# Even and odd mixer blocks followed by two hybrid attention layers

A Trainium2 kernel in raw Bass, and a series of changes to it. Each change is traced through the code, then its result is given.

Five engines run their own instruction streams, ordered only by counting semaphores, through an even block, an odd block and a two-pass loop of hybrid layers. Projections stream weight quads: SP loads `raw`, Activation rounds it to `w_hi`, Pool forms the remainder `w_lo`, and Tensor multiplies hi and lo parts into two alternating pairs of PSUM banks, `k.acc[c % 2]`, which are reused when `acc_free` has counted the readers. Activations are transposed through `k.tb`, split by Activation into a hi part and by Vector into a lo part, and reported by `t_hi_ready` and `t_lo_ready`. Most working tensors are regions placed over one shared stretch of SBUF, so their lifetimes follow the semaphore chain. Semaphores are not reset between loop passes; thresholds add a multiple of the loop index instead.

## The inputs

The reference program's inputs, by name, type and shape:

~~~text
x: float32 [1, 256, 2048]
mem: float32 [1, 256, 2048]
mem_norm_g: float32 [2048]
e_ln_g: float32 [1, 2048]
e_w_in: float32 [1, 2048, 7192]
e_w_mem_kv: float32 [1, 2048, 1024]
e_w_out: float32 [1, 2048, 2048]
na_q_norm: float32 [1, 128]
na_k_norm: float32 [1, 128]
na_rpb: float32 [1, 6, 15, 31]
dn_conv_w: float32 [1, 5, 2304]
dn_a_log: float32 [1, 2, 6]
dn_dt_bias: float32 [1, 2, 6]
dn_out_norm: float32 [1, 128]
e_mem_q_norm: float32 [1, 128]
e_mem_k_norm: float32 [1, 128]
o_ln_g: float32 [1, 2048]
o_w_in: float32 [1, 2048, 7168]
o_w_mem_kv: float32 [1, 2048, 1024]
o_w_out: float32 [1, 2048, 2048]
df_q_norm: float32 [1, 128]
df_k_norm: float32 [1, 128]
df_lambda: float32 [1, 4, 128]
df_subln: float32 [1, 256]
o_mem_q_norm: float32 [1, 128]
o_mem_k_norm: float32 [1, 128]
positions_2: int32 [1, 256]
norm_g_2: float32 [2, 2048]
w_in_2: float32 [2, 2048, 14416]
mla_cq_norm_2: float32 [2, 512]
mla_ckv_norm_2: float32 [2, 512]
mla_w_uq_2: float32 [2, 512, 1536]
mla_w_ukv_2: float32 [2, 512, 2048]
mla_q_norm_2: float32 [2, 192]
mla_k_norm_2: float32 [2, 192]
sgu_v_norm_2: float32 [2, 1024]
sgu_w_s_2: float32 [2, 8, 128, 128]
sgu_b_s_2: float32 [2, 8, 128]
gla_w_a2_2: float32 [2, 16, 512]
gla_b_a_2: float32 [2, 512]
gla_o_norm_2: float32 [2, 256]
w_branch_2: float32 [2, 3, 1024, 2048]
w_out_2: float32 [2, 2048, 2048]
~~~

## The kernel

This version passes the check below. Parts that the changes do not touch are left out, as marked.

~~~python
import math
from contextlib import ExitStack
import numpy as np
import concourse.bass as bass
from concourse import mybir
F32 = mybir.dt.float32
F32R = mybir.dt.float32r
BF16 = mybir.dt.bfloat16
I32 = mybir.dt.int32
ACT = mybir.ActivationFunctionType
ALU = mybir.AluOpType
AX = mybir.AxisListType.X
P128 = 128
D = 2048
SEQ = 256
TILES = SEQ // P128
KT = D // P128
CW = 512
EPS = 1e-6
HD = 128
SCALE = HD ** -0.5
NEG = -1e30
NA_H, DN_H, MEM_H, DF_H = 6, 6, 4, 6
GRID_W, NA_WIN_W, NA_WIN_H = 64, 16, 8
DN_C = 64
TAPS = 5
E_NAQ, E_NAK, E_NAV, E_NAG = 0, 6, 12, 18
E_DNQ, E_DNK, E_DNV, E_DNG = 24, 30, 36, 42
E_MQ, E_MG = 48, 52
BA = 4 * DN_H
BA_COL = 6144
O_Q, O_K, O_V, O_G, O_MQ, O_MG = 0, 12, 24, 36, 48, 52
LAM_INIT = 0.8 - 0.6 * math.exp(-0.3)
H_IN = 14416
MLA_H, MLA_R, MLA_QK = 8, 64, 192
MLA_SCALE = MLA_QK ** -0.5
GLA_H = 4
GLA_TAU = 16.0
ROPE_THETA = 10000.0
SLOTS = 4
def layout(parts):
    at, out = 0, {}
    for name, width in parts:
        out[name] = (at, width)
        at += width
    return out, at
FIRST_SMALL, FIRST_W = layout([
# ... lines 48 to 52 left out
HYB_SMALL, HYB_W = layout([
# ... lines 54 to 56 left out
CONSTS, CONST_W = layout([
# ... lines 58 to 60 left out
MASKS, MASK_W = layout([
# ... lines 62 to 69 left out
    def put(name, a):
        o, w = CONSTS[name]
        f[:, o:o + w] = np.asarray(a, np.float32).reshape(128, w)
# ... lines 73 to 90 left out
    def mask(name, a):
        o, w = MASKS[name]
        m[:, o:o + w] = np.asarray(a, np.float32).reshape(128, w)
    mask("incl_f", same & (r <= c))
    mask("incl_b", same & (r >= c))
    mask("strict_f", same & (r < c))
    mask("strict_b", same & (r > c))
    def level(s):
        return (r // (2 * s) == c // (2 * s)) & (r % (2 * s) < s) & (c % (2 * s) >= s)
    mask("up", np.stack([level(1 << n) for n in range(7)], axis=1))
    mask("down", np.stack([level(1 << n).T for n in range(6)], axis=1))
    mask("eye", r == c)
    mask("tril_t", r <= c)
    return f, m
class Core:
    def __init__(self, nc, ctx):
        self.nc, self.ctx = nc, ctx
    def sem(self, name):
        s = self.ctx.enter_context(self.nc.semaphore(name))
        self.__dict__[name] = s
        return s
def wait(e, sem, value, per=0):
    if isinstance(per, int):
        if value + per > 0:
            e.wait_ge(sem, value + per)
    else:
        e.wait_ge(sem, per + value)
def settle(k, e):
    e.wait_ge(k.first_ready, 1)
def place_memory(k, nc, slab):
    base = 0
    at = [slab]
    def take(name, shape, dt, offset=None):
        size = int(np.prod(shape[1:])) * (2 if dt == BF16 else 4)
        if offset is None:
            offset = at[0]
            at[0] += (size + 31) // 32 * 32
        t = nc.alloc_sbuf_tensor_at(name, list(shape), dt, offset=offset)
        k.__dict__[name] = t
        return t
    take("raw", [128, SLOTS, 4, CW], F32)
    take("w_hi", [128, 2, 4, CW], F32R)
    take("w_lo", [128, 2, 4, CW], F32R)
    take("x_hi", [128, KT, SEQ], F32R)
    take("x_lo", [128, KT, SEQ], F32R)
    small = at[0]
    take("first_small", [128, FIRST_W], F32, small)
    take("hyb_small", [128, HYB_W], F32, small)
    at[0] += (max(FIRST_W, HYB_W) * 4 + 31) // 32 * 32
    take("consts", [128, CONST_W], F32)
    take("masks", [128, MASK_W], BF16)
    take("stat", [128, 256], F32)
    take("rope2", [128, 2, 2, 32], F32)
    take("pos_int", [128, TILES], I32)
# ... lines 145 to 149 left out
    def region(name, word, shape, dt=F32):
        assert word * 4 + int(np.prod(shape[1:])) * 4 <= k.u_words * 4, (name, word, shape, k.u_words)
        return take(name, shape, dt, u + word * 4)
    region("P", 0, [128, 56, TILES, 128])
    region("ba_cols", 14336, [128, TILES, BA])
    region("mkv", 14384, [128, 8, TILES, 128])
    region("X", 0, [128, TILES, D])
    region("H", 4096, [128, TILES, D])
    region("okv", 8192, [128, 8, TILES, 128])
    region("mask_f32", 8192, [128, MASK_W])
    region("qkT", 16432, [128, 4, 128])
    region("prob", 16944, [128, 2, TILES, SEQ])
    region("pT", 17968, [128, 4, 128])
    region("prob_rows", 16944, [128, 12, 128])
    region("nabias", 18480, [128, TILES, SEQ])
    region("Z", 0, [128, 24, TILES, 128])
    region("cqkv", 6144, [128, 8, TILES, 128])
    region("cT_hi", 2048, [128, 2, 4, SEQ], F32R)
    region("cT_lo", 4096, [128, 2, 4, SEQ], F32R)
    region("mq", 8192, [128, MLA_H, TILES, MLA_QK])
    region("mk", 11264, [128, MLA_H, TILES, MLA_QK])
    region("mv", 14336, [128, MLA_H, TILES, 128])
    region("krope", 18480, [128, TILES, MLA_R])
    region("sq192", 16944, [128, 8, MLA_QK])
    region("rT", 18480 + 128, [64, 4, 128])
    region("suv", 8192, [128, 16, TILES, 128])
    k.su, k.sv = k.suv[:, 0:8, :, :], k.suv[:, 8:16, :, :]
    region("wsT", 6144, [128, 8, 128])
    region("sq2048", 16432, [128, 8, TILES, 128])
    region("gqkv", 12288, [128, 16, TILES, 128])
    region("g_ar", 7168, [128, TILES, 16])
    region("g_arT", 7424, [16, SEQ])
    region("g_wa", 7680, [16, GLA_H * 128])
    region("g_S", 6144, [128, GLA_H, 256])
    for n, name in enumerate(["g_B", "g_qT", "g_kT", "g_M"]):
        region(name, 8192 + 1024 * n, [128, 1024])
    region("g_E", 16432, [128, 1024])
    region("g_AT", 17456, [128, 1024])
    region("g_qd", 18480, [128, GLA_H, 128])
    region("g_O", 8192, [128, GLA_H, TILES, 256])
    region("g_sq", 10240, [128, GLA_H, TILES, 256])
    region("yT_hi", 6144, [128, 24, SEQ], F32R)
    region("yT_lo", 12288, [128, 24, SEQ], F32R)
    region("merged", 0, [128, 16, TILES, 128])
    region("gate", 4096, [128, 2, TILES, CW])
    dn_memory(k, region)
def block_group(t, blk, n):
    return t[:, blk:blk + n]
def sp_quad(k, sp, a, m, src, width):
    wait(sp, k.lo_ready, a - SLOTS + 1, 4 * m)
    sp.dma_start(k.raw[:, a % SLOTS, :, :width], src).then_inc(k.raw_loaded[a % SLOTS], 16)
def act_quad(k, act, a, m, width):
    wait(act, k.raw_loaded[a % SLOTS], 16 * (a // SLOTS + 1), 16 * m)
    wait(act, k.quad_used, a - 1, 4 * m)
    act.activation(k.w_hi[:, a % 2, :, :width], k.raw[:, a % SLOTS, :, :width],
                   ACT.Copy).then_inc(k.hi_ready, 1)
def pool_quad(k, pool, a, m, width):
    wait(pool, k.hi_ready, a + 1, 4 * m)
    pool.tensor_tensor(k.w_lo[:, a % 2, :, :width], k.raw[:, a % SLOTS, :, :width],
                       k.w_hi[:, a % 2, :, :width].bitcast(F32), ALU.subtract).then_inc(k.lo_ready, 1)
def pe_quad(k, pe, a, m, c, cm, x_hi, x_lo, kt0, width, first, last):
    wait(pe, k.lo_ready, a + 1, 4 * m)
    if first:
        wait(pe, k.acc_free, c - 1, 2 * cm)
    for kk in range(4):
        kt = kt0 + kk
        for t in range(TILES):
            out = k.acc[c % 2][t][:, :width]
            tok = slice(t * 128, t * 128 + 128)
            wh, wl = k.w_hi[:, a % 2, kk, :width], k.w_lo[:, a % 2, kk, :width]
            pe.matmul(out, x_hi[:, kt, tok], wh, start=first and kk == 0, stop=False)
            pe.matmul(out, x_hi[:, kt, tok], wl, start=False, stop=False)
            mm = pe.matmul(out, x_lo[:, kt, tok], wh, start=False, stop=last and kk == 3)
    mm.then_inc(k.quad_used, 1)
    return mm
class Seg:
    def __init__(self, name, w, kq, col, n, width=CW):
        self.name, self.w, self.kq, self.col, self.n, self.width = name, w, kq, col, n, width
        self.unroll = {4: 2, 3: 2, 1: 4}[kq]
# ... lines 229 to 247 left out
def sp_seg(k, sp, s, w, qm=0):
    wq = w.rearrange("(j kk p) n -> p j kk n", kk=4, p=128)
    def body(i, a, m, c, cm):
        for j in range(s.kq):
            sp_quad(k, sp, a + j, m, wq[:, j, :, bass.ds(i * s.width + s.col, s.width)], s.width)
    walk(sp, s, body, qm)
def act_seg(k, act, s, qm=0):
    def body(i, a, m, c, cm):
        for j in range(s.kq):
            act_quad(k, act, a + j, m, s.width)
    walk(act, s, body, qm)
def pool_seg(k, pool, s, qm=0):
    def body(i, a, m, c, cm):
        for j in range(s.kq):
            pool_quad(k, pool, a + j, m, s.width)
    walk(pool, s, body, qm)
def pe_seg(k, pe, s, x_hi, x_lo, qm=0, cm=0, kt0=0):
    def body(i, a, m, c, cmi):
        for j in range(s.kq):
            mm = pe_quad(k, pe, a + j, m, c, cmi, x_hi, x_lo, kt0 + 4 * j, s.width, j == 0, j == s.kq - 1)
    walk(pe, s, body, qm, cm)
def dve_store_seg(k, dve, s, out, qm=0, cm=0):
    def body(i, a, m, c, cmi):
        wait(dve, k.quad_used, a + s.kq, 4 * m)
        for t in range(TILES):
            dst = out(i, t)
# ... lines 274 to 276 left out
            ins = dve.tensor_copy(dst, src)
        ins.then_inc(k.acc_free, 1)
    walk(dve, s, body, qm, cm)
def pe_transpose(k, pe, src, n_kt, ga, gm, call, callm=0):
    wait(pe, k.tsrc_ready, call + 1, callm)
    for g in range(n_kt // 2):
        wait(pe, k.t_lo_ready, ga + g - 1, 2 * gm)
        for j in range(2):
            for t in range(TILES):
                mm = pe.transpose(k.tb[(ga + g) % 2][:, (2 * j + t) * 128:(2 * j + t + 1) * 128],
                                  src(2 * g + j, t), k.ident)
        mm.then_inc(k.t_ready, 1)
def act_transpose(k, act, hi, n_kt, gain, ga, gm):
    for g in range(n_kt // 2):
        wait(act, k.t_ready, ga + g + 1, 2 * gm)
        for j in range(2):
            kt = 2 * g + j
            src = k.tb[(ga + g) % 2][:, j * 256:j * 256 + 256]
            ins = act.activation(hi[:, kt, :], src, ACT.Copy,
                                 scale=1.0 if gain is None else gain[:, kt:kt + 1])
        ins.then_inc(k.t_hi_ready, 1)
def dve_transpose(k, dve, hi, lo, n_kt, gain, ga, gm):
    for g in range(n_kt // 2):
        wait(dve, k.t_hi_ready, ga + g + 1, 2 * gm)
        for j in range(2):
            kt = 2 * g + j
            src = k.tb[(ga + g) % 2][:, j * 256:j * 256 + 256]
            if gain is None:
                ins = dve.tensor_tensor(lo[:, kt, :], src, hi[:, kt, :].bitcast(F32), ALU.subtract)
            else:
                ins = dve.scalar_tensor_tensor(lo[:, kt, :], src, gain[:, kt:kt + 1],
                                               hi[:, kt, :].bitcast(F32), ALU.mult, ALU.subtract)
        ins.then_inc(k.t_lo_ready, 1)
def act_rstd(k, act, out, ss, width):
    act.activation(out, ss, ACT.Ln, scale=1.0 / width, bias=k.eps)
    act.drain()
    return act.activation(out, out, ACT.Exp, scale=-0.5)
def act_ln(k, act):
    for t in range(TILES):
        act.activation(k.H[:, t, :], k.X[:, t, :], ACT.Square, accum_out=k.stat[:, t:t + 1])
    act.drain()
    act_rstd(k, act, k.stat[:, 2:4], k.stat[:, 0:2], D).then_inc(k.ln_rstd, 1)
def dve_ln(k, dve, n, m=0):
    wait(dve, k.ln_rstd, n + 1, m)
    for t in range(TILES):
        ins = dve.tensor_scalar(k.H[:, t, :], k.X[:, t, :], k.stat[:, 2 + t:3 + t], None, ALU.mult)
    ins.then_inc(k.tsrc_ready, 1)
def ln_tile(k):
    return lambda kt, t: k.H[:, t, kt * 128:kt * 128 + 128]
def spread(col, d):
    return col.unsqueeze(2).broadcast_to([col.shape[0], col.shape[1], d])
def spread_rows(row, n):
    return row.unsqueeze(1).broadcast_to([row.shape[0], n, row.shape[1]])
# ... lines 330 to 338 left out
def act_norm(k, act, r, col, width, n, m=0):
    wait(act, k.ss_ready, n + 1, m)
    s = k.stat[:, col:col + r]
    act_rstd(k, act, s, s, width).then_inc(k.rs_ready, 1)
def rows128(blocks):
    return blocks.rearrange("p b t d -> p (b t) d")
def pe_att_qk(k, pe, u, m, q, kk):
    wait(pe, k.at_in, u + 1, m)
    for j, blk in enumerate((q, kk)):
        for t in range(TILES):
            mm = pe.transpose(k.tb[0][:, (2 * j + t) * 128:(2 * j + t + 1) * 128], blk[:, t, :], k.ident)
    mm.then_inc(k.at_qk, 1)
def pe_att_scores(k, pe, u, m):
    wait(pe, k.at_qkT, u + 1, m)
    for t in range(TILES):
        mm = pe.matmul(k.tb[1][:, t * 256:t * 256 + 256], k.qkT[:, t, :],
                       k.qkT[:, 2:4, :].rearrange("p b d -> p (b d)"), start=True, stop=True)
    mm.then_inc(k.at_s, 1)
# ... lines 357 to 371 left out
def dve_att_qkT(k, dve, u, m, gain):
    wait(dve, k.at_qk, u + 1, m)
    ps = k.tb[0].rearrange("p (b d) -> p b d", d=128)
    if gain is None:
        ins = dve.tensor_copy(k.qkT[:, :, :], ps)
    else:
# ... lines 378 to 380 left out
def dve_att_scores(k, dve, u, m, prob, scale, bias=None, mask=None, col=8):
    wait(dve, k.at_s, u + 1, m)
    ps = k.tb[1].rearrange("p (t s) -> p t s", t=2)
    if bias is None:
        dve.tensor_scalar(prob, ps, scale, None, ALU.mult)
    else:
# ... lines 387 to 400 left out
def act_att_pT(k, act, n, m):
    wait(act, k.at_pT, n + 1, m)
    act.activation(k.pT[:, :, :].rearrange("p b d -> p (b d)"), k.tb[2][:, :], ACT.Copy).then_inc(k.at_pT_sb, 1)
# ... lines 404 to 411 left out
DN_RUNS = [(d, b, t) for d in range(2) for b in range(2) for t in ((0, 1) if d == 0 else (1, 0))]
LEVELS = 6
# ... lines 414 to 432 left out
def dn_conv_groups():
    return [(w, g) for w in range(3) for g in range(3)]
# ... lines 435 to 530 left out
def heads3(bank):
    return bank[:, 0:384].rearrange("p (h d) -> p h d", d=128)
# ... lines 533 to 657 left out
def gate_rows(k, blk, n):
    return rows128(k.P[:, blk:blk + n, :, :])
def act_silu_first(k, act, which, parts):
    wait(act, k.proj_in, which + 1)
    for blk, n in parts:
        ins = act.activation(gate_rows(k, blk, n), gate_rows(k, blk, n), ACT.Silu)
    ins.then_inc(k.silu_done, 1)
    act.preload_act_table_set(TABLES)
def v_first(k, blk):
    return lambda kt: k.P[:, blk, kt, :]
# ... lines 668 to 693 left out
def qk_gain(k, dve, col, a, b):
    g = k.stat[:, col:col + 1]
    dve.scalar_tensor_tensor(g, k.fs(a), SCALE, k.fs(b), ALU.mult, ALU.mult)
# ... lines 697 to 715 left out
def y_even(kt):
    return E_NAG + kt if kt < 6 else E_DNG + kt - 6 if kt < 12 else E_MG + kt - 12
def y_odd(kt):
    return O_G + kt if kt < 12 else O_MG + kt - 12
def dve_residual(k, dve, s, qm=0, cm=0):
    def body(i, a, m, c, cmi):
        wait(dve, k.quad_used, a + s.kq, 4 * m)
        for t in range(TILES):
            x = k.X[:, t, bass.ds(i * CW, CW)]
            ins = dve.tensor_tensor(x, k.acc[c % 2][t][:, :], x, ALU.add)
        ins.then_inc(k.acc_free, 1)
    walk(dve, s, body, qm, cm)
    return None
# ... lines 729 to 735 left out
def even_pe(k, pe):
    pe_transpose(k, pe, ln_tile(k), KT, 0, 0, 0)
    wait(pe, k.t_lo_ready, 8)
    pe_seg(k, pe, k.seg["e_kv"], k.x_hi, k.x_lo)
    pe_seg(k, pe, k.seg["o_kv"], k.x_hi, k.x_lo)
    pe_transpose(k, pe, ln_tile(k), KT, 8, 0, 1)
    wait(pe, k.t_lo_ready, 16)
    for name in ("e_p0", "e_p1", "e_p2"):
        pe_seg(k, pe, k.seg[name], k.x_hi, k.x_lo)
# ... lines 745 to 749 left out
    pe_transpose(k, pe, lambda kt, t: k.P[:, y_even(kt), t, :], KT, 16, 0, 2)
    wait(pe, k.t_lo_ready, 24)
    pe_seg(k, pe, k.seg["e_out"], k.x_hi, k.x_lo)
def act_load_x(k, act, groups, src, per=0):
    wait(act, k.t_lo_ready, groups, per)
    act.dma_start(k.X[:, :, :], src).then_inc(k.x_loaded, 16)
def even_act(k, act):
    act.wait_ge(k.x_loaded, 16)
    act.wait_ge(k.first_ready, 1)
    act_ln(k, act)
    wait(act, k.tsrc_ready, 1)
    act.dma_start(k.X[:, :, :], k.x_dram).then_inc(k.x_loaded, 16)
    act_transpose(k, act, k.x_hi, KT, k.fs("mem_g"), 0, 0)
    act_seg(k, act, k.seg["e_kv"])
    act_seg(k, act, k.seg["o_kv"])
    act.wait_ge(k.x_loaded, 32)
    wait(act, k.t_ready, 8)
    act_ln(k, act)
    act_transpose(k, act, k.x_hi, KT, k.fs("e_ln"), 8, 0)
# ... lines 769 to 786 left out
def even_dve(k, dve):
    dve.wait_ge(k.x_loaded, 16)
    dve_ln(k, dve, 0)
    dve_transpose(k, dve, k.x_hi, k.x_lo, KT, k.fs("mem_g"), 0, 0)
# ... lines 791 to 793 left out
    dve.drain().then_inc(k.okv_in, 1)
    dve.wait_ge(k.x_loaded, 32)
    dve_ln(k, dve, 1)
    dve_transpose(k, dve, k.x_hi, k.x_lo, KT, k.fs("e_ln"), 8, 0)
# ... lines 798 to 821 left out
    dve.drain()
    dve.tensor_tensor(gate_rows(k, E_DNG, 6), gate_rows(k, E_DNG, 6), o, ALU.mult).then_inc(k.tsrc_ready, 1)
    dve_transpose(k, dve, k.x_hi, k.x_lo, KT, None, 16, 0)
    dve.wait_ge(k.x_loaded, 48)
    dve_residual(k, dve, k.seg["e_out"])
    dve.drain().then_inc(k.x_done, 1)
def rope_tables(k, blocks):
    def table(name):
        return k.cs(name).rearrange("p (t d) -> p t d", t=2).unsqueeze(1).broadcast_to([128, blocks, TILES, 64])
    return table("cos"), table("sin")
# ... lines 832 to 886 left out
def odd_sp(k, sp):
    sp_seg(k, sp, k.seg["o_p"], k.o_w_in)
    sp_seg(k, sp, k.seg["o_out"], k.o_w_out)
def odd_pe(k, pe):
    pe_transpose(k, pe, ln_tile(k), KT, 24, 0, 3)
    wait(pe, k.t_lo_ready, 32)
    pe_seg(k, pe, k.seg["o_p"], k.x_hi, k.x_lo)
    df_units(k, pe, "pe")
    mem_units(k, pe, "pe", OM_U0, OM_OUT0, None)
    pe_transpose(k, pe, lambda kt, t: k.P[:, y_odd(kt), t, :], KT, 32, 0, 4)
    wait(pe, k.t_lo_ready, 40)
    pe_seg(k, pe, k.seg["o_out"], k.x_hi, k.x_lo)
def act_store_x(k, act, n, m=0):
    wait(act, k.x_done, n + 1, m)
    act.dma_start(k.out_rows, k.X[:, :, :]).then_inc(k.x_stored, 16)
    act_ln(k, act)
# ... lines 903 to 919 left out
def odd_dve(k, dve):
# ... lines 921 to 961 left out
    dve.scalar_tensor_tensor(g, gate_rows(k, O_Q, 12), 1.0 - LAM_INIT, g, ALU.mult, ALU.mult)\
       .then_inc(k.tsrc_ready, 1)
    dve_transpose(k, dve, k.x_hi, k.x_lo, KT, None, 32, 0)
    dve.wait_ge(k.x_loaded, 64)
    dve_residual(k, dve, k.seg["o_out"])
    dve.drain().then_inc(k.x_done, 1)
H_QUADS, H_CHUNKS, H_GROUPS, H_CALLS, H_NORMS = 168, 54, 32, 7, 7
# ... lines 969 to 971 left out
ROUND = 12582912.0
# ... lines 973 to 996 left out
def act_positions(k, act):
    wait(act, k.angles, 1)
    act.activation(k.rope2[:, :, :, :], k.rope2[:, :, :, :], ACT.Sin).then_inc(k.rope_ready, 1)
def sumsq(dve, x, sq, out):
    dve.tensor_tensor(sq, x, x, ALU.mult)
    dve.drain()
    return dve.tensor_reduce(out, sq, mybir.AxisListType.XY, ALU.add)
def hyb_seg(k, name):
    return k.seg[name]
# ... lines 1006 to 1026 left out
H_GATE = 8272
MERGE_QUADS = 18
def merge_chunks(s):
    for j in range(2):
        for b in range(3):
            n = 3 * j + b
            yield j, b, s.q0 + 6 * n, s.c0 + 2 * n
# ... lines 1034 to 1084 left out
def dve_mla(k, dve, l):
    for h in range(MLA_H):
        u, n, um = H_UNIT0 + h, H_OUT0 + h, l * MLA_H
        wait(dve, k.at_qk, u + 1, um)
        dve.tensor_copy(k.qkT[:, :, :], k.tb[0].rearrange("p (b d) -> p b d", d=128))
        dve.tensor_copy(k.rT[:, :, :], k.tb[1][0:64, :].rearrange("p (b d) -> p b d", d=128)).then_inc(k.at_qkT, 1)
        wait(dve, k.at_s, u + 1, um)
        p, ps = k.prob[:, 0, :, :], k.tb[2].rearrange("p (t s) -> p t s", t=2)
        dve.scalar_tensor_tensor(p[:, 0, 0:128], ps[:, 0, 0:128], MLA_SCALE, k.cs("causal"), ALU.mult, ALU.add)
        dve.tensor_scalar(p[:, 1, 0:128], ps[:, 1, 0:128], MLA_SCALE, None, ALU.mult)
        dve.scalar_tensor_tensor(p[:, 1, 128:256], ps[:, 1, 128:256], MLA_SCALE, k.cs("causal"), ALU.mult, ALU.add)
        dve.drain()
        for t in range(TILES):
            dve.tensor_reduce(k.stat[:, 8 + t:9 + t], p[:, t, 0:128 * (t + 1)], AX, ALU.max)
        dve.drain()
        dve.tensor_scalar(k.stat[:, 8:10], k.stat[:, 8:10], -1.0, None, ALU.mult).then_inc(k.at_max, 1)
        dve_att_out(k, dve, n, um, k.Z[:, h, :, :])
def dve_mla_norm(k, dve, l, x, gain, n):
    cos, sin = (k.rope2[:, c, :, :].unsqueeze(1).broadcast_to([128, 4, TILES, 32]) for c in range(2))
    for half in range(2):
        xh = x[:, 4 * half:4 * half + 4, :, :]
        r = xh.rearrange("p h t d -> p (h t) d")
        dve_norm(k, dve, r, k.sq192[:, :, :], 200, MLA_QK, n + half, l * H_NORMS)
        dve.tensor_tensor(r, r, spread_rows(k.hs(gain), 8), ALU.mult)
        dve.drain()
        tmp = k.sq192[:, 0:4, 0:128].rearrange("p a (x t d) -> p x a t d", x=2, t=2)
        dve_rope(dve, xh[:, :, :, 128:160], xh[:, :, :, 160:192], cos, sin, tmp[:, 0], tmp[:, 1])
def pe_sgu(k, pe, l):
    wait(pe, k.sg_in, 1, l)
    for g in range(8):
        mm = pe.matmul(k.tb[g // 2][:, (g % 2) * 256:(g % 2) * 256 + 256], k.wsT[:, g, :],
                       k.sv[:, g, :, :].rearrange("p t d -> p (t d)"), start=True, stop=True)
    mm.then_inc(k.sg_mix, 1)
def dve_sgu(k, dve, l):
    wait(dve, k.gelu_done, 1, l)
    for t in range(TILES):
        ins = sumsq(dve, k.sv[:, :, t, :].unsqueeze(1), k.sq2048[:, :, t, :].unsqueeze(1), k.stat[:, 200 + t:201 + t])
    ins.then_inc(k.ss_ready, 1)
    wait(dve, k.rs_ready, H_NORM0 + 6, l * H_NORMS)
    for t in range(TILES):
        dve.scalar_tensor_tensor(k.sv[:, :, t, :], k.sv[:, :, t, :], k.stat[:, 200 + t:201 + t],
                                 k.hs("sgu_v").rearrange("p (b d) -> p b d", d=128), ALU.mult, ALU.mult)
    wait(dve, k.ws_loaded, 16, l * 16)
# ... lines 1128 to 1130 left out
    for g in range(8):
        ps = k.tb[g // 2][:, (g % 2) * 256:(g % 2) * 256 + 256].rearrange("p (t d) -> p t d", t=2)
        dve.scalar_tensor_tensor(k.su[:, g, :, :], ps, k.hs("bs")[:, g:g + 1], k.su[:, g, :, :], ALU.add, ALU.mult)
    dve.drain()
    z = rows128(k.Z[:, 8:16, :, :])
    dve.tensor_tensor(z, z, rows128(k.su[:, :, :, :]), ALU.mult)
def segs(x):
    return x[:, :].rearrange("p (s d) -> p s d", d=128)
# ... lines 1139 to 1205 left out
def dve_gla(k, dve, l):
# ... lines 1207 to 1209 left out
    for h in range(GLA_H):
        dve.tensor_scalar(z[:, h, :], k.tb[1 + h // 2][:, (h % 2) * 256:(h % 2) * 256 + 256],
                          k.hs("ba")[:, h:h + 1], None, ALU.add)
    dve.drain().then_inc(k.gl_z_sb, 1)
    dve.scalar_tensor_tensor(e, k.g_B[:, :], -1.0, k.g_B[:, :], ALU.mult, ALU.min).then_inc(k.gl_abs, 1)
    wait(dve, k.gl_ln, 1, l)
    dve.scalar_tensor_tensor(e, k.g_B[:, :], 0.0, e, ALU.min, ALU.subtract)
    dve.drain()
    dve.tensor_scalar(e, e, 1.0 / GLA_TAU, None, ALU.mult)
    dve.drain()
    for s in range(8):
        dve.tensor_tensor_scan(segs(k.g_B)[:, s, :], k.cs("ones"), segs(k.g_E)[:, s, :], 0.0, ALU.mult, ALU.add)
    dve.drain()
    b4 = k.g_B[:, :].rearrange("p (h t d) -> p h t d", h=GLA_H, t=2)
    e4 = k.g_E[:, :].rearrange("p (h t d) -> p h t d", h=GLA_H, t=2)
    dve.tensor_tensor(e4[:, :, 0, :], b4[:, :, 0, 127:128].broadcast_to([128, GLA_H, 128]), b4[:, :, 0, :], ALU.subtract)
    dve.tensor_copy(e4[:, :, 1, :], b4[:, :, 1, :])
    dve.drain().then_inc(k.gl_edge, 1)
    wait(dve, k.gl_edge_e, 1, l)
    wait(dve, k.gl_qkT_sb, 1, l)
    q4, k4 = (x[:, :].rearrange("p (h t d) -> p h t d", h=GLA_H, t=2) for x in (k.g_qT, k.g_kT))
    dve.tensor_tensor(k.g_qd[:, :, :], q4[:, :, 1, :], e4[:, :, 1, :], ALU.mult)
    dve.tensor_tensor(k.g_M[:, 0:512].rearrange("p (h d) -> p h d", h=4), k4[:, :, 0, :], e4[:, :, 0, :], ALU.mult)\
       .then_inc(k.gl_kd, 1)
    wait(dve, k.gl_S_sb, 1, l)
    settle(k, dve)
    dve.drain().then_inc(k.gl_m, 1)
    for level in range(1, 9):
        half = 1 << (level - 1)
        if level < 8:
            r, w = 1024 // (2 * half), 2 * half
            B, E, M, Q, K = (x[:, :].rearrange("p (r w) -> p r w", w=w) for x in (k.g_B, k.g_E, k.g_M, k.g_qT, k.g_kT))
            dve.tensor_tensor(E, B, B[:, :, half - 1:half].broadcast_to([128, r, w]), ALU.subtract)
            dve.drain()
            dve.scalar_tensor_tensor(k.g_E[:, :], k.g_E[:, :], -1.0, k.g_E[:, :], ALU.mult, ALU.min)\
               .then_inc(k.gl_d, 1)
        wait(dve, k.gl_a, level, l * 8)
        settle(k, dve)
        at, prev = segs(k.g_AT), level - 1
        mask = k.ms("eye") if prev == 0 else k.ms("up")[:, (prev - 1) * 128:prev * 128]
        for n in range(2):
            ps = k.tb[2 * (prev % 2) + n].rearrange("p (s d) -> p s d", d=128)
            if prev == 0:
                dve.tensor_tensor(at[:, 4 * n:4 * n + 4, :], ps, spread_rows(mask, 4), ALU.mult)
            else:
                dve.copy_predicated(at[:, 4 * n:4 * n + 4, :], spread_rows(mask.bitcast(mybir.dt.int16), 4), ps)
        if level < 8:
            wait(dve, k.gl_e, level, l * 7)
            dve.tensor_tensor(M[:, :, 0:half], K[:, :, 0:half], E[:, :, 0:half], ALU.mult)
            dve.tensor_tensor(M[:, :, half:w], Q[:, :, half:w], E[:, :, half:w], ALU.mult)
            dve.drain().then_inc(k.gl_m, 1)
    dve.drain().then_inc(k.gl_att, 1)
    wait(dve, k.gl_o, 1, l)
    for h in range(GLA_H):
        dve.tensor_copy(k.g_O[:, h, :, :], k.tb[h].rearrange("p (t d) -> p t d", t=2))
    dve.drain()
    o = k.g_O[:, :, :, :].rearrange("p h t d -> p (h t) d")
    dve_norm(k, dve, o, k.g_sq[:, :, :, :].rearrange("p h t d -> p (h t) d"), 200, 256, H_NORM0 + 6, l * H_NORMS)
    dve.tensor_tensor(o, o, spread_rows(k.hs("gla_o"), 8), ALU.mult)
    dve.drain()
    for t in range(TILES):
        z = k.Z[:, 16:24, t, :].rearrange("p (h b) d -> p h b d", b=2)
        ins = dve.tensor_tensor(z, z, k.g_O[:, :, t, :].rearrange("p h (b d) -> p h b d", b=2), ALU.mult)
    return ins
def hybrid_pe(k, pe, l):
    qm, cm, gm, cl = l * (H_QUADS // 4), l * (H_CHUNKS // 2), l * (H_GROUPS // 2), l * H_CALLS
    g, c = H_GROUP0, H_CALL0
    pe_transpose(k, pe, ln_tile(k), KT, g, gm, c, cl)
    wait(pe, k.t_lo_ready, g + 8, 2 * gm)
    for name in ("h_p0", "h_p1", "h_p2"):
        pe_seg(k, pe, k.seg[name], k.x_hi, k.x_lo, qm, cm)
    for j in range(2):
        pe_transpose(k, pe, lambda kt, t: k.cqkv[:, 4 * j + kt, t, :], 4, g + 8 + 2 * j, gm, c + 1 + j, cl)
    wait(pe, k.t_lo_ready, g + 12, 2 * gm)
    pe_seg(k, pe, k.seg["h_uq"], k.cT_hi[:, 0], k.cT_lo[:, 0], qm, cm)
    pe_seg(k, pe, k.seg["h_ukv"], k.cT_hi[:, 1], k.cT_lo[:, 1], qm, cm)
    pe_mla(k, pe, l)
    for name in ("h_p3", "h_p4", "h_p5", "h_p6", "h_p7"):
        pe_seg(k, pe, k.seg[name], k.x_hi, k.x_lo, qm, cm)
    pe_sgu(k, pe, l)
    pe_gla(k, pe, l)
    for b in range(3):
        pe_transpose(k, pe, lambda kt, t: k.Z[:, 8 * b + kt, t, :], 8, g + 12 + 4 * b, gm, c + 3 + b, cl)
    wait(pe, k.t_lo_ready, g + 24, 2 * gm)
    settle(k, pe)
    s = k.seg["h_merge"]
    with pe.Fori(0, 2) as i:
        for j, b, a, ch in merge_chunks(s):
            m, chm = i * (MERGE_QUADS // 2) + qm, i * 6 + cm
            for n in range(4):
                pe_quad(k, pe, a + n, m, ch, chm, k.x_hi, k.x_lo, 4 * n, CW, n == 0, n == 3)
            for n in range(2):
                pe_quad(k, pe, a + 4 + n, m, ch + 1, chm, k.yT_hi, k.yT_lo, 8 * b + 4 * n, CW, n == 0, n == 1)
    pe_transpose(k, pe, lambda kt, t: k.merged[:, kt, t, :], KT, g + 24, gm, c + 6, cl)
    wait(pe, k.t_lo_ready, g + 32, 2 * gm)
    settle(k, pe)
    pe_seg(k, pe, k.seg["h_out"], k.x_hi, k.x_lo, qm, cm)
def hybrid_act(k, act, l):
    qm, gm = l * (H_QUADS // 4), l * (H_GROUPS // 2)
    g = H_GROUP0
    wait(act, k.x_done, 2, l)
    act.dma_start(k.hyb_small[:, :], k.hyb_dram[l]).then_inc(k.hs_loaded, 16)
    act_store_x(k, act, 1, l)
    wait(act, k.hs_loaded, 16, l * 16)
    act_transpose(k, act, k.x_hi, KT, k.hs("ln"), g, gm)
    for name in ("h_p0", "h_p1", "h_p2"):
        act_seg(k, act, k.seg[name], qm)
    act_norm(k, act, 4, 200, 512, H_NORM0, l * H_NORMS)
    act_transpose(k, act, k.cT_hi[:, 0], 4, k.hs("cq"), g + 8, gm)
    act_transpose(k, act, k.cT_hi[:, 1], 4, k.hs("ckv"), g + 10, gm)
    act_seg(k, act, k.seg["h_uq"], qm)
    act_seg(k, act, k.seg["h_ukv"], qm)
    z = rows128(k.Z[:, 0:8, :, :])
    wait(act, k.za_in, 1, l)
    act.activation(z, z, ACT.Silu).then_inc(k.za_silu, 1)
    act.preload_act_table_set(TABLES)
    for n in range(4):
        act_norm(k, act, 8, 200, MLA_QK, H_NORM0 + 1 + n, l * H_NORMS)
    act_mla(k, act, l)
    act.dma_start(k.wsT[:, :, :], k.ws_dram[l]).then_inc(k.ws_loaded, 16)
    act.dma_start(k.g_wa[:, :], k.wa_dram[l]).then_inc(k.wa_loaded, 16)
    for name in ("h_p3", "h_p4", "h_p5", "h_p6", "h_p7"):
        act_seg(k, act, k.seg[name], qm)
    wait(act, k.p7_in, 1, l)
    for x in (k.su, k.sv):
        act.activation(rows128(x[:, :, :, :]), rows128(x[:, :, :, :]), ACT.Gelu_apprx_tanh)
    z = rows128(k.Z[:, 8:24, :, :])
    act.activation(z, z, ACT.Silu)
    act.drain().then_inc(k.gelu_done, 1)
    act.preload_act_table_set(TABLES)
    act_norm(k, act, 2, 200, 1024, H_NORM0 + 5, l * H_NORMS)
    act_gla(k, act, l)
    act_norm(k, act, 8, 200, 256, H_NORM0 + 6, l * H_NORMS)
    for b in range(3):
        act_transpose(k, act, k.yT_hi[:, 8 * b:8 * b + 8], 8, None, g + 12 + 4 * b, gm)
    s = k.seg["h_merge"]
    with act.Fori(0, 2) as i:
        for j, b, a, c in merge_chunks(s):
            m = i * (MERGE_QUADS // 2) + qm
            for n in range(6):
                act_quad(k, act, a + n, m, CW)
            n = 3 * j + b
            wait(act, k.quad_used, a + 4, 4 * m)
            per = i * 6 + l * 12
            wait(act, k.gate_free, n + 1, per)
            for t in range(TILES):
                ins = act.activation(k.gate[:, n % 2, t, :], k.acc[c % 2][t][:, :], ACT.Sigmoid)
            ins.then_inc(k.gate_ready, 1)
    act.preload_act_table_set(TABLES)
    act_transpose(k, act, k.x_hi, KT, None, g + 24, gm)
    act_load_x(k, act, g + 32, k.out_rows, 2 * gm)
    act_seg(k, act, k.seg["h_out"], qm)
def hybrid_dve(k, dve, l):
    qm, cm, gm = l * (H_QUADS // 4), l * (H_CHUNKS // 2), l * (H_GROUPS // 2)
    g = H_GROUP0
    dve_ln(k, dve, H_LN0, l)
    wait(dve, k.hs_loaded, 16, l * 16)
    dve_transpose(k, dve, k.x_hi, k.x_lo, KT, k.hs("ln"), g, gm)
    wait(dve, k.x_stored, 32, l * 16)
    dve_store_seg(k, dve, k.seg["h_p0"], lambda i, t: k.cqkv[:, 4 * i:4 * i + 4, t, :], qm, cm)
    dve_store_seg(k, dve, k.seg["h_p1"], lambda i, t: k.krope[:, t, :], qm, cm)
    dve_store_seg(k, dve, k.seg["h_p2"], lambda i, t: k.Z[:, 4 * i:4 * i + 4, t, :], qm, cm)
    dve.drain().then_inc(k.za_in, 1)
    for c in range(2):
        x = k.cqkv[:, 4 * c:4 * c + 4, :, :].rearrange("p b t d -> p t b d")
        sq = k.prob_rows[:, 0:8, :].rearrange("p (t b) d -> p t b d", t=2)
        ins = sumsq(dve, x, sq, k.stat[:, 200 + 2 * c:202 + 2 * c])
        if c == 0:
            dve.drain()
    ins.then_inc(k.ss_ready, 1)
    wait(dve, k.rs_ready, H_NORM0 + 1, l * H_NORMS)
    for c in range(2):
        for t in range(TILES):
            x = k.cqkv[:, 4 * c:4 * c + 4, t, :]
            dve.tensor_scalar(x, x, k.stat[:, 200 + 2 * c + t:201 + 2 * c + t], None, ALU.mult)
    dve.drain().then_inc(k.tsrc_ready, 2)
    dve_transpose(k, dve, k.cT_hi[:, 0], k.cT_lo[:, 0], 4, k.hs("cq"), g + 8, gm)
    dve_transpose(k, dve, k.cT_hi[:, 1], k.cT_lo[:, 1], 4, k.hs("ckv"), g + 10, gm)
    dve_store_seg(k, dve, k.seg["h_uq"], lambda i, t: k.mq[:, 2 * i:2 * i + 2, t, :], qm, cm)
    s = k.seg["h_ukv"]
    for i in range(s.n):
        wait(dve, k.quad_used, s.q0 + i + 1, 4 * qm)
        for t in range(TILES):
            ps = k.acc[(s.c0 + i) % 2][t][:, :].rearrange("p (h x d) -> p h x d", h=2, x=2)
            dve.tensor_copy(k.mk[:, 2 * i:2 * i + 2, t, 0:128], ps[:, :, 0, :])
            ins = dve.tensor_copy(k.mv[:, 2 * i:2 * i + 2, t, :], ps[:, :, 1, :])
        ins.then_inc(k.acc_free, 1)
    for t in range(TILES):
        dve.tensor_copy(k.mk[:, :, t, 128:192], spread_rows(k.krope[:, t, :], MLA_H))
    dve.drain()
    wait(dve, k.rope_ready, 1)
    dve_mla_norm(k, dve, l, k.mq, "q_g", H_NORM0 + 1)
    dve_mla_norm(k, dve, l, k.mk, "k_g", H_NORM0 + 3)
    wait(dve, k.za_silu, 1, l)
    settle(k, dve)
    dve.drain().then_inc(k.at_in, MLA_H)
    dve_mla(k, dve, l)
    dve.drain()
    dve_store_seg(k, dve, k.seg["h_p3"], lambda i, t: k.suv[:, bass.ds(4 * i, 4), t, :], qm, cm)
    dve_store_seg(k, dve, k.seg["h_p4"], lambda i, t: k.Z[:, 8 + 4 * i:12 + 4 * i, t, :], qm, cm)
    dve_store_seg(k, dve, k.seg["h_p5"], lambda i, t: k.gqkv[:, bass.ds(4 * i, 4), t, :], qm, cm)
    dve_store_seg(k, dve, k.seg["h_p6"], lambda i, t: k.g_ar[:, t, :], qm, cm)
    dve_store_seg(k, dve, k.seg["h_p7"], lambda i, t: k.Z[:, 16 + 4 * i:20 + 4 * i, t, :], qm, cm)
    dve.drain().then_inc(k.p7_in, 1)
    dve_sgu(k, dve, l)
    dve_gla(k, dve, l)
    dve.drain().then_inc(k.tsrc_ready, 3)
    for b in range(3):
        dve_transpose(k, dve, k.yT_hi[:, 8 * b:8 * b + 8], k.yT_lo[:, 8 * b:8 * b + 8], 8, None, g + 12 + 4 * b, gm)
    s = k.seg["h_merge"]
    with dve.Fori(0, 2) as i:
        for j, b, a, c in merge_chunks(s):
            n = 3 * j + b
            m = i * (MERGE_QUADS // 2) + qm
            wait(dve, k.gate_ready, n + 1, i * 6 + l * 12)
            dve.sem_inc(k.acc_free, 1)
            wait(dve, k.quad_used, a + 6, 4 * m)
            for t in range(TILES):
                gate = k.gate[:, n % 2, t, :].rearrange("p (b d) -> p b d", b=4)
                acc = k.acc[(c + 1) % 2][t][:, :].rearrange("p (b d) -> p b d", b=4)
                out = k.merged[:, bass.ds(i * 8 + 4 * j, 4), t, :]
                ins = dve.tensor_tensor(out if b == 0 else gate, gate, acc, ALU.mult)
            ins.then_inc(k.acc_free, 1)
            if b:
                dve.drain()
                for t in range(TILES):
                    gate = k.gate[:, n % 2, t, :].rearrange("p (b d) -> p b d", b=4)
                    out = k.merged[:, bass.ds(i * 8 + 4 * j, 4), t, :]
                    dve.tensor_tensor(out, out, gate, ALU.add)
            dve.drain().then_inc(k.gate_free, 1)
    dve.drain().then_inc(k.tsrc_ready, 1)
    dve_transpose(k, dve, k.x_hi, k.x_lo, KT, None, g + 24, gm)
    wait(dve, k.x_loaded, 80, l * 16)
    settle(k, dve)
    dve_residual(k, dve, k.seg["h_out"], qm, cm)
    dve.drain().then_inc(k.x_done, 1)
TABLES = "natural_log_exp_and_others"
SEMS = """hi_ready lo_ready quad_used acc_free tsrc_ready t_ready t_hi_ready t_lo_ready x_loaded ln_rstd
ss_ready rs_ready at_in at_qk at_qkT at_s at_max at_p at_pT at_pT_sb at_o at_done silu_done proj_in
bias_loaded okv_in okv_saved okv_loaded first_ready x_done x_stored small_loaded mask_loaded
dn_in cv_in cv_t cv_silu cv_back cv_bt cv_conv cv_zero dg_z dg_e dg_g dg_sum dg_G dg_exp
dn_tok dn_tr dn_trs dn_kk dn_dec dn_exp dn_am dn_y dn_ys dn_z dn_inv dn_uw dn_uws dn_state dn_ws
dn_vnew dn_ds lam_s lam_e df_comb
hs_loaded pos_loaded angles rope_ready za_in za_silu p7_in gelu_done ws_loaded wa_loaded sg_in sg_mix
gl_in gl_arT gl_arT_sb gl_z gl_z_sb gl_abs gl_ln gl_qkT gl_qkT_sb gl_edge gl_edge_e gl_kd gl_kdt gl_kdt_sb
gl_S gl_S_sb gl_m gl_a gl_d gl_e gl_att gl_o gate_ready gate_free x_out""".split()
def plan(k):
    k.seg = {}
    q = c = 0
    for s in (Seg("e_kv", None, 4, 0, 2), Seg("o_kv", None, 4, 0, 2),
              Seg("e_p0", None, 4, 0, 12), Seg("e_p1", None, 4, BA_COL, 1, BA), Seg("e_p2", None, 4, BA_COL + BA, 2),
              Seg("e_out", None, 4, 0, 4), Seg("o_p", None, 4, 0, 14), Seg("o_out", None, 4, 0, 4),
              Seg("h_p0", None, 4, 0, 2), Seg("h_p1", None, 4, 1024, 1, MLA_R), Seg("h_p2", None, 4, 1088, 2),
              Seg("h_uq", None, 1, 0, 4, 384), Seg("h_ukv", None, 1, 0, 4),
              Seg("h_p3", None, 4, 2112, 4), Seg("h_p4", None, 4, 4160, 2), Seg("h_p5", None, 4, 5184, 4),
              Seg("h_p6", None, 4, 7232, 1, 16), Seg("h_p7", None, 4, 7248, 2),
              Seg("h_merge", None, 3, 0, 24), Seg("h_out", None, 4, 0, 4)):
        s.q0, s.c0 = q, c
        q += s.kq * s.n
        c += s.n
        k.seg[s.name] = s
    assert q - k.seg["h_p0"].q0 == H_QUADS and c - k.seg["h_p0"].c0 == H_CHUNKS
def build(nc, t, only_first=False):
    with ExitStack() as ctx:
# ... lines 1474 to 1479 left out
        k.tb = [ctx.enter_context(nc.psum_tensor(f"tb{n}", [128, 512], F32)) for n in range(4)]
        k.tb = [b[:, :] for b in k.tb]
        k.acc = [[ctx.enter_context(nc.psum_tensor(f"acc{n}{m}", [128, 512], F32)) for m in range(2)] for n in range(2)]
        for name in SEMS:
            k.sem(name)
        k.raw_loaded = [ctx.enter_context(nc.semaphore(f"raw_loaded{n}")) for n in range(SLOTS)]
# ... lines 1486 to 1493 left out
        def _(sp):
            sp.dma_start(k.X[:, :, :], k.mem_dram).then_inc(k.x_loaded, 16)
            sp.dma_start(k.mask_f32[:, :], k.masks_dram).then_inc(k.mask_loaded, 16)
            sp.dma_start(k.pos_int[:, :], k.pos_dram).then_inc(k.pos_loaded, 16)
# ... lines 1498 to 1510 left out
        def _(pool):
            for name in ("e_kv", "o_kv", "e_p0", "e_p1", "e_p2", "e_out", "o_p", "o_out"):
                pool_seg(k, pool, k.seg[name])
            with pool.Fori(0, 2) as l:
                hybrid_pool(k, pool, l)
# ... lines 1516 to 1524 left out
        def _(dve):
# ... lines 1526 to 1528 left out
            dve.wait_ge(k.small_loaded, 32)
            dve.tensor_copy(k.masks[:, :], k.mask_f32[:, :]).then_inc(k.first_ready, 1)
            dve_positions(k, dve)
            dve.sem_inc(k.gate_free, 2)
            even_dve(k, dve)
            odd_dve(k, dve)
# ... lines 1535 to 1537 left out
        def _(pe):
            pe.wait_ge(k.first_ready, 1)
            even_pe(k, pe)
            odd_pe(k, pe)
            with pe.Fori(0, 2) as l:
                hybrid_pe(k, pe, l)
def fold(a, kt):
    return np.ascontiguousarray(np.reshape(a, (kt, 128)).T)
def rows(a):
    a = np.reshape(a, (1, -1))
    return np.broadcast_to(a, (128, a.shape[1]))
# ... lines 1549 to 1567 left out
def tokens(a):
    return np.ascontiguousarray(np.reshape(a, (TILES, 128, -1)).transpose(1, 0, 2))
# ... lines 1570 to 1577 left out
def kernel(**inputs):
# ... lines 1579 to 1596 left out
    for name, a in arrays.items():
        a = np.ascontiguousarray(a)
        feed["in_" + name] = a
        aps[name] = nc.dram_tensor("in_" + name, a.shape, mybir.dt.from_np(a.dtype), kind="ExternalInput").ap()
    aps["okv_dram"] = nc.dram_tensor("okv_scratch", [128, 8, TILES, 128], F32).ap()
    out = nc.dram_tensor("out_x", [SEQ, D], F32, kind="ExternalOutput").ap()
# ... lines 1603 to 1607 left out
~~~

## The check

Each version is built for the chip and then run in the instruction-level simulator with its race detector on. The run must end, and the outputs must be finite and agree with the reference within bounds. A version can fail by a data race (a PSUM bank conflict among them), a semaphore race, a deadlock, NaN or inf, wrong values, a read of memory that it has not written, or a refusal by the build. The simulator fills memory that was never written with NaN and refuses most reads of bytes that still belong to an earlier tile.

## Change 1, to the kernel above

~~~diff
--- before.py
+++ after.py
@@ -1244,7 +1244,6 @@
             dve.scalar_tensor_tensor(k.g_E[:, :], k.g_E[:, :], -1.0, k.g_E[:, :], ALU.mult, ALU.min)\
                .then_inc(k.gl_d, 1)
         wait(dve, k.gl_a, level, l * 8)
-        settle(k, dve)
         at, prev = segs(k.g_AT), level - 1
         mask = k.ms("eye") if prev == 0 else k.ms("up")[:, (prev - 1) * 128:prev * 128]
         for n in range(2):
@@ -1291,7 +1290,6 @@
     for b in range(3):
         pe_transpose(k, pe, lambda kt, t: k.Z[:, 8 * b + kt, t, :], 8, g + 12 + 4 * b, gm, c + 3 + b, cl)
     wait(pe, k.t_lo_ready, g + 24, 2 * gm)
-    settle(k, pe)
     s = k.seg["h_merge"]
     with pe.Fori(0, 2) as i:
         for j, b, a, ch in merge_chunks(s):
~~~

The change removes two `settle` calls, the one after the `gl_a` wait in `dve_gla` and the one before the `h_merge` loop in `hybrid_pe`. Two things are to be checked: whether the `gl_a` wait alone orders the reads of `k.tb` and the writes of `g_AT` at every level, and whether the `t_lo_ready` wait alone covers `yT_hi` and `yT_lo` before the merge matmuls.

At each level Vector waits for `gl_a` to reach `level` plus 8 per earlier pass, then reads `k.tb[2 * (prev % 2) + n]`: banks 0 and 1 at odd levels, 2 and 3 at even ones. `first_ready` reports that `k.masks` is filled. Activation waits for it before the `act_ln` that raises `ln_rstd`, and `dve_ln(k, dve, 0)` waits for `ln_rstd`, so Vector is past that event before the layer loop. The removed wait said nothing about the products; `gl_a` alone did. Writes of `g_AT` at levels 1 to 7 are closed by `dve.drain().then_inc(k.gl_m, 1)`, those of level 8 by the drain for `gl_att`.

Up to this wait a layer's transposes make 8 groups for the norm, 2 + 2 for `cqkv` and 4 for each of three `Z` calls: 24. `dve_transpose` raises `t_lo_ready` after writing lo, having waited for `t_hi_ready`, which Activation raises after writing hi. The threshold `g + 24` therefore covers `yT_hi` and `yT_lo`. Tensor already passed `pe.wait_ge(k.first_ready, 1)` before `even_pe`.

Verdict: it passes the check.

Result: the version passed the check.

## Change 2, to the kernel above

~~~diff
--- before.py
+++ after.py
@@ -1232,7 +1232,6 @@
     dve.tensor_tensor(k.g_M[:, 0:512].rearrange("p (h d) -> p h d", h=4), k4[:, :, 0, :], e4[:, :, 0, :], ALU.mult)\
        .then_inc(k.gl_kd, 1)
     wait(dve, k.gl_S_sb, 1, l)
-    settle(k, dve)
     dve.drain().then_inc(k.gl_m, 1)
     for level in range(1, 9):
         half = 1 << (level - 1)
~~~

The change removes the `settle` call between the `gl_S_sb` wait and the drain that first increments `gl_m` in `dve_gla`. Two things are to be checked: whether the `gl_S_sb` wait holds back that `gl_m` increment in both passes of the layer loop, and whether the work that `gl_m` releases on other engines is safe with no wait on `first_ready` there.

Inside the layer loop `wait(dve, k.gl_S_sb, 1, l)` takes the second branch of `wait`, with thresholds 1 and 2 in the two passes. It stands in Vector's stream directly before `dve.drain().then_inc(k.gl_m, 1)`, and the sequencer does not reach the drain until the wait is met. The Trainium skill's "PSUM — Partial Sum Buffer" states that a drain waits for the engine to go fully idle, so the increment also reports the writes of `g_qd` and `g_M` as finished. `gl_m` still rises 1 + 7 = 8 times a pass.

`first_ready` rises once, when `dve.tensor_copy(k.masks[:, :], k.mask_f32[:, :])` completes. Activation executes `act.wait_ge(k.first_ready, 1)` before the `act_ln` that raises `ln_rstd`, and Vector waits for `ln_rstd` in `dve_ln(k, dve, 0)`, long before `dve_gla`. Vector's own `gl_m` increment thus already lies after the mask copy, and so does whatever it releases. Tensor has in addition waited for `first_ready` before `even_pe`. The removed wait could hold nothing back.

Verdict: it passes the check.

Result: the version passed the check.

## Change 3, to the kernel above

~~~diff
--- before.py
+++ after.py
@@ -172,8 +172,9 @@
     region("krope", 18480, [128, TILES, MLA_R])
     region("sq192", 16944, [128, 8, MLA_QK])
     region("rT", 18480 + 128, [64, 4, 128])
+    region("su", 8192, [128, 8, TILES, 128])
+    region("sv", 10240, [128, 8, TILES, 128])
     region("suv", 8192, [128, 16, TILES, 128])
-    k.su, k.sv = k.suv[:, 0:8, :, :], k.suv[:, 8:16, :, :]
     region("wsT", 6144, [128, 8, 128])
     region("sq2048", 16432, [128, 8, TILES, 128])
     region("gqkv", 12288, [128, 16, TILES, 128])
~~~

`su` and `sv` become separately placed tensors at words 8192 and 10240, where they were slices of `suv`. Two things are to be checked: whether the two regions cover exactly the bytes of the two halves of `suv`, and whether the `h_p3` stores through `suv` stay ordered before the accesses through `su` and `sv` in `hybrid_act`, `dve_sgu` and `pe_sgu`.

`suv` takes 16 · 2 · 128 = 4096 words from 8192, up to 12288. The new `su` takes 8 · 2 · 128 = 2048 words, 8192 to 10240, and `sv` the next 2048, 10240 to 12288. Blocks 0 to 7 and 8 to 15 of `suv` occupy just those words, so the bytes match.

The `h_p3` segment has four chunks of four blocks and writes all 16 through `k.suv[:, bass.ds(4 * i, 4), t, :]`. Vector then runs `dve.drain().then_inc(k.p7_in, 1)`, and Activation waits for `p7_in` before its Gelu, so time order holds. What the diff breaks is ownership. `su` and `suv` are now two separately placed tensors, and no store shown before the Gelu goes through `su`. The first access, `act.activation(rows128(x[:, :, :, :]), rows128(x[:, :, :, :]), ACT.Gelu_apprx_tanh)` with `x = k.su`, reads bytes that still belong to `suv`, and the simulator refuses such a read. Only the simulator's rule is broken: a chip would read the same, correctly ordered bytes.

Verdict: it reads memory that it has not written, or goes out of bounds.

Result: the version read memory that it had not written, or went out of bounds.

~~~text
RuntimeError: Attempt to read data for sbuf tensor su_83 (id: 40) accessed memory that's potentially conflicting with
  - suv_85 (line 128, 
~~~

## Change 4, on top of change 1

~~~diff
--- before.py
+++ after.py
@@ -115,8 +115,6 @@
             e.wait_ge(sem, value + per)
     else:
         e.wait_ge(sem, per + value)
-def settle(k, e):
-    e.wait_ge(k.first_ready, 1)
 def place_memory(k, nc, slab):
     base = 0
     at = [slab]
@@ -172,8 +170,9 @@
     region("krope", 18480, [128, TILES, MLA_R])
     region("sq192", 16944, [128, 8, MLA_QK])
     region("rT", 18480 + 128, [64, 4, 128])
+    region("su", 8192, [128, 8, TILES, 128])
+    region("sv", 10240, [128, 8, TILES, 128])
     region("suv", 8192, [128, 16, TILES, 128])
-    k.su, k.sv = k.suv[:, 0:8, :, :], k.suv[:, 8:16, :, :]
     region("wsT", 6144, [128, 8, 128])
     region("sq2048", 16432, [128, 8, TILES, 128])
     region("gqkv", 12288, [128, 16, TILES, 128])
@@ -1232,7 +1231,6 @@
     dve.tensor_tensor(k.g_M[:, 0:512].rearrange("p (h d) -> p h d", h=4), k4[:, :, 0, :], e4[:, :, 0, :], ALU.mult)\
        .then_inc(k.gl_kd, 1)
     wait(dve, k.gl_S_sb, 1, l)
-    settle(k, dve)
     dve.drain().then_inc(k.gl_m, 1)
     for level in range(1, 9):
         half = 1 << (level - 1)
@@ -1300,7 +1298,6 @@
                 pe_quad(k, pe, a + 4 + n, m, ch + 1, chm, k.yT_hi, k.yT_lo, 8 * b + 4 * n, CW, n == 0, n == 1)
     pe_transpose(k, pe, lambda kt, t: k.merged[:, kt, t, :], KT, g + 24, gm, c + 6, cl)
     wait(pe, k.t_lo_ready, g + 32, 2 * gm)
-    settle(k, pe)
     pe_seg(k, pe, k.seg["h_out"], k.x_hi, k.x_lo, qm, cm)
 def hybrid_act(k, act, l):
     qm, gm = l * (H_QUADS // 4), l * (H_GROUPS // 2)
@@ -1352,7 +1349,8 @@
             wait(act, k.gate_free, n + 1, per)
             for t in range(TILES):
                 ins = act.activation(k.gate[:, n % 2, t, :], k.acc[c % 2][t][:, :], ACT.Sigmoid)
-            ins.then_inc(k.gate_ready, 1)
+            ins.then_inc(k.acc_free, 1)
+            act.drain().then_inc(k.gate_ready, 1)
     act.preload_act_table_set(TABLES)
     act_transpose(k, act, k.x_hi, KT, None, g + 24, gm)
     act_load_x(k, act, g + 32, k.out_rows, 2 * gm)
@@ -1399,7 +1397,6 @@
     dve_mla_norm(k, dve, l, k.mq, "q_g", H_NORM0 + 1)
     dve_mla_norm(k, dve, l, k.mk, "k_g", H_NORM0 + 3)
     wait(dve, k.za_silu, 1, l)
-    settle(k, dve)
     dve.drain().then_inc(k.at_in, MLA_H)
     dve_mla(k, dve, l)
     dve.drain()
@@ -1420,7 +1417,6 @@
             n = 3 * j + b
             m = i * (MERGE_QUADS // 2) + qm
             wait(dve, k.gate_ready, n + 1, i * 6 + l * 12)
-            dve.sem_inc(k.acc_free, 1)
             wait(dve, k.quad_used, a + 6, 4 * m)
             for t in range(TILES):
                 gate = k.gate[:, n % 2, t, :].rearrange("p (b d) -> p b d", b=4)
@@ -1438,7 +1434,6 @@
     dve.drain().then_inc(k.tsrc_ready, 1)
     dve_transpose(k, dve, k.x_hi, k.x_lo, KT, None, g + 24, gm)
     wait(dve, k.x_loaded, 80, l * 16)
-    settle(k, dve)
     dve_residual(k, dve, k.seg["h_out"], qm, cm)
     dve.drain().then_inc(k.x_done, 1)
 TABLES = "natural_log_exp_and_others"
~~~

The change deletes `settle` and its remaining calls, places `su` and `sv` as separate tensors, and moves the gate chunk's `acc_free` increment from `hybrid_dve` to `hybrid_act`, with `gate_ready` now on a drain. Two things are to be checked: whether each `acc_free` value that `pe_quad` awaits proves its `k.acc` bank has been read, and whether `su` and `sv` match the halves of `suv`.

A merge step has two chunks: the Sigmoid now frees the gate chunk on Activation and Vector's product frees the other, 12 · 2 = 24 increments a layer for 24 chunks. The totals fit, but the order does not. Activation's Sigmoid of step `n + 1` needs its own chunk's matmuls and `gate_free` at `n + 2`; with the initial 2, that asks only for products up to `n - 1`. It can therefore raise `acc_free` before product `n` has read its bank, and meet Tensor's wait to refill that bank. This is a semaphore race.

It lies in the merge loop, which follows `gelu_done`; another fault comes before it. `su` spans words 8192 to 10240, `sv` 10240 to 12288, the exact halves of `suv`, but all three are now separately placed tensors. The `h_p3` stores write through `k.suv`. After `wait(act, k.p7_in, 1, l)` Activation's Gelu reads `k.su`, whose bytes still belong to `suv`, and the simulator refuses the read. A chip would read the right bytes there.

Verdict: it reads memory that it has not written, or goes out of bounds.

Result: the version read memory that it had not written, or went out of bounds.

~~~text
RuntimeError: Attempt to read data for sbuf tensor su_83 (id: 40) accessed memory that's potentially conflicting with
  - suv_85 (line 126, 
~~~

## Change 5, on top of change 2

~~~diff
--- before.py
+++ after.py
@@ -1232,6 +1232,7 @@
     dve.tensor_tensor(k.g_M[:, 0:512].rearrange("p (h d) -> p h d", h=4), k4[:, :, 0, :], e4[:, :, 0, :], ALU.mult)\
        .then_inc(k.gl_kd, 1)
     wait(dve, k.gl_S_sb, 1, l)
+    settle(k, dve)
     dve.drain().then_inc(k.gl_m, 1)
     for level in range(1, 9):
         half = 1 << (level - 1)
@@ -1353,7 +1354,8 @@
             wait(act, k.gate_free, n + 1, per)
             for t in range(TILES):
                 ins = act.activation(k.gate[:, n % 2, t, :], k.acc[c % 2][t][:, :], ACT.Sigmoid)
-            ins.then_inc(k.gate_ready, 1)
+            ins.then_inc(k.acc_free, 1)
+            act.drain().then_inc(k.gate_ready, 1)
     act.preload_act_table_set(TABLES)
     act_transpose(k, act, k.x_hi, KT, None, g + 24, gm)
     act_load_x(k, act, g + 32, k.out_rows, 2 * gm)
@@ -1400,7 +1402,6 @@
     dve_mla_norm(k, dve, l, k.mq, "q_g", H_NORM0 + 1)
     dve_mla_norm(k, dve, l, k.mk, "k_g", H_NORM0 + 3)
     wait(dve, k.za_silu, 1, l)
-    settle(k, dve)
     dve.drain().then_inc(k.at_in, MLA_H)
     dve_mla(k, dve, l)
     dve.drain()
~~~

The change restores `settle` before the first `gl_m` increment, removes it before `at_in`, and makes the gate's Sigmoid increment `acc_free`, with `gate_ready` moved to a drain. Two things are to be checked: whether `acc_free` rises exactly once per freed chunk, given `dve.sem_inc` in `hybrid_dve`, and whether the `za_silu` wait and drain suffice before `at_in`.

A merge step uses two chunks and now makes three increments of `acc_free`: Activation's last Sigmoid, `dve.sem_inc(k.acc_free, 1)`, and Vector's product through `ins.then_inc(k.acc_free, 1)`. With twelve steps a layer that is 36 increments for 24 chunks. Take `c0 = s.c0` in the first pass. Chunk `c0 + 3` reuses the bank of step 0's product and waits for `c0 + 2`, which should mean that this product has been read.

Step 0's Sigmoid gives `c0 + 1`, which lets chunk `c0 + 2` start. The next count can come from Vector's `sem_inc`, or from step 1's Sigmoid, whose own waits ask only for that chunk's matmuls and `gate_free >= 2`, given at the start by `dve.sem_inc(k.gate_free, 2)`. Nothing orders these two engines' increments, so Tensor's wait can pass after either, with the product of step 0 still unread. That is a semaphore race on `acc_free`.

Before `at_in`, the `za_silu` wait covers the Silu and the drain covers `mq` and `mk`; that place holds.

Verdict: it fails with a semaphore race.

Result: the version failed with a semaphore race.

~~~text
SemaphoreRace: PE (I-12823) waits for semaphore $103 acc_free >= 69, which can be met by DVE (I-6578) (incremented it to 69) and also by Activation (I-3899) (incremented it to 71): on hardware the wait may pass after either.
~~~

## Change 6, to the kernel above

~~~diff
--- before.py
+++ after.py
@@ -1354,7 +1354,8 @@
             wait(act, k.gate_free, n + 1, per)
             for t in range(TILES):
                 ins = act.activation(k.gate[:, n % 2, t, :], k.acc[c % 2][t][:, :], ACT.Sigmoid)
-            ins.then_inc(k.gate_ready, 1)
+            ins.then_inc(k.acc_free, 1)
+            act.drain().then_inc(k.gate_ready, 1)
     act.preload_act_table_set(TABLES)
     act_transpose(k, act, k.x_hi, KT, None, g + 24, gm)
     act_load_x(k, act, g + 32, k.out_rows, 2 * gm)
~~~

In the merge loop of `hybrid_act` the last Sigmoid now increments `acc_free`, and `gate_ready` is incremented by a drain that follows. Two things are to be checked: whether `acc_free` counts each chunk once across `hybrid_act` and `hybrid_dve`, and whether the value that `pe_quad` awaits guarantees that the `k.acc` bank it overwrites has been read.

In merge step `n` Tensor fills `ch` for the gate and `ch + 1` for the product. Activation's Sigmoid reads the first and now raises `acc_free`. Vector, after `gate_ready`, still executes `dve.sem_inc(k.acc_free, 1)` for that same chunk, and raises it again after the product. Two chunks thus give three increments, 36 a layer for the 24 chunks of `h_merge`.

Before chunk `c`, `pe_quad` waits for `c - 1`, intended as proof that chunk `c - 2`, in the same bank, has been read. In the first pass, with `c0 = s.c0`, chunk `c0 + 3` waits for `c0 + 2`. Step 0's Sigmoid gives `c0 + 1`. The missing count can come from Vector's `sem_inc` of step 0, or from Activation's Sigmoid of step 1: chunk `c0 + 2` could start at `c0 + 1`, and `gate_free` begins at 2. The two are unordered, and neither follows Vector's read of chunk `c0 + 1`. Tensor's wait can pass after either engine and overwrite an unread bank: a semaphore race.

Verdict: it fails with a semaphore race.

Result: the version failed with a semaphore race.

~~~text
SemaphoreRace: PE (I-12824) waits for semaphore $103 acc_free >= 69, which can be met by DVE (I-6579) (incremented it to 69) and also by Activation (I-3899) (incremented it to 71): on hardware the wait may pass after either.
~~~

## Change 7, to the kernel above

~~~diff
--- before.py
+++ after.py
@@ -1291,7 +1291,6 @@
     for b in range(3):
         pe_transpose(k, pe, lambda kt, t: k.Z[:, 8 * b + kt, t, :], 8, g + 12 + 4 * b, gm, c + 3 + b, cl)
     wait(pe, k.t_lo_ready, g + 24, 2 * gm)
-    settle(k, pe)
     s = k.seg["h_merge"]
     with pe.Fori(0, 2) as i:
         for j, b, a, ch in merge_chunks(s):
~~~

The change removes the `settle` call between the `t_lo_ready` wait and the `h_merge` loop in `hybrid_pe`. Two things are to be checked: whether the `t_lo_ready` wait for `g + 24` ensures that `yT_hi` and `yT_lo` are complete in both passes of the layer loop, and whether the waits inside `pe_quad` alone guard the weights and `k.acc` banks from the loop's first iteration.

A hybrid layer makes 8 transpose groups for the norm, 2 + 2 for `cqkv` and 3 · 4 for the `Z` calls, 24 up to this point, then 8 for `merged`: 32 in all, equal to the step `2 * gm` between passes. `dve_transpose` raises `t_lo_ready` after writing a group's lo part, and before that it waited for `t_hi_ready`, raised after Activation's hi write. So `g + 24` plus 32 per earlier pass means that all twelve `yT` groups are complete in both tensors.

In the loop, `pe_quad` waits for `lo_ready` at `a + 1` plus `4 * m`. Pool raises it after `w_lo`, having waited for Activation's `w_hi`, so the first quad's weights are ready. `wait(pe, k.acc_free, c - 1, 2 * cm)` asks that chunk `c - 2`, in the same bank, be freed, and it applies to every chunk of the loop, at its first quad, where `n == 0`. The deleted wait only repeated `pe.wait_ge(k.first_ready, 1)`, which Tensor executes before `even_pe`, and that count was already met.

Verdict: it passes the check.

Result: the version passed the check.
